# Final stage: token tile 0's output normalisation and shift moved from the vector engine to the tensor and scalar engines

A Trainium2 kernel in raw Bass, reviewed for correctness before it was run.

## The reference

~~~python
import jax, jax.numpy as jnp
from jax import lax
import numpy as np
D_MODEL = 2048
BATCH = 1
SEQ = 256
DEPTH = 1
CHUNK = 64
MIX_WIDTH = D_MODEL
RET_HEADS = 4
RET_DIM = MIX_WIDTH // 2 // RET_HEADS
RET_WIDTH = RET_HEADS * RET_DIM
ATT_Q_HEADS = 16
ATT_KV_HEADS = 2
ATT_GROUP = ATT_Q_HEADS // ATT_KV_HEADS
ATT_DIM = (MIX_WIDTH - RET_WIDTH) // ATT_Q_HEADS
ATT_WIDTH = ATT_Q_HEADS * ATT_DIM
ATT_KV_WIDTH = ATT_KV_HEADS * ATT_DIM
WINDOW = 128
WINDOW_CHUNKS = WINDOW // CHUNK
D_FF = 5632
CONV_WIDTH = 3
RET_ROT_BASE = 10000.0
EPS = 1e-6
IN_WIDTH = 4 * RET_WIDTH + ATT_WIDTH + 2 * ATT_KV_WIDTH
N_MOD = 6
kernel_name = "hybrid_retention_swa_convglu_adaln"
def rms_norm(x, g):
    xf = x.astype(jnp.float32)
    y = xf * lax.rsqrt(jnp.mean(xf * xf, axis=-1, keepdims=True) + EPS)
    return (y * g.astype(jnp.float32)).astype(x.dtype)
def modulate(h, shift, scale):
    return h * (1.0 + scale[:, None, :]) + shift[:, None, :]
def rotate_pairs(x, cos, sin):
    x1 = x[..., 0::2]
    x2 = x[..., 1::2]
    c = cos[None, :, None, :].astype(x.dtype)
    s = sin[None, :, None, :].astype(x.dtype)
    return jnp.stack([x1 * c - x2 * s, x1 * s + x2 * c], axis=-1).reshape(x.shape)
def retention(q, k, v, g):
    B, S, _ = q.shape
    NC = S // CHUNK
    q = q.reshape(B, S, RET_HEADS, RET_DIM)
    k = k.reshape(B, S, RET_HEADS, RET_DIM)
    v = v.reshape(B, S, RET_HEADS, RET_DIM)
    pos = jnp.arange(S, dtype=jnp.float32)
    freq = RET_ROT_BASE ** (-jnp.linspace(0.0, 1.0, RET_DIM // 2, dtype=jnp.float32))
    ang = pos[:, None] * freq[None, :]
    cos, sin = jnp.cos(ang), jnp.sin(ang)
    q = rotate_pairs(q, cos, sin)
    k = rotate_pairs(k, cos, sin) * (RET_DIM ** -0.5)
    log_gamma = jnp.log(1.0 - 2.0 ** (-5.0 - jnp.arange(RET_HEADS, dtype=jnp.float32)))
    idx = jnp.arange(CHUNK, dtype=jnp.float32)
    intra_decay = jnp.exp(log_gamma[:, None, None] * jnp.abs(idx[:, None] - idx[None, :]))
    k_decay = jnp.exp(log_gamma[:, None] * (CHUNK - 1 - idx)[None, :])
    q_decay = jnp.exp(log_gamma[:, None] * (idx + 1.0)[None, :])
    chunk_decay = jnp.exp(log_gamma * CHUNK)
    qc = q.reshape(B, NC, CHUNK, RET_HEADS, RET_DIM)
    kc = k.reshape(B, NC, CHUNK, RET_HEADS, RET_DIM)
    vc = v.reshape(B, NC, CHUNK, RET_HEADS, RET_DIM)
    scores = jnp.einsum('bnchd,bnmhd->bnhcm', qc, kc) * intra_decay
    intra = jnp.einsum('bnhcm,bnmhe->bnche', scores, vc)
    def step(state, inp):
        qn, kn, vn = inp
        cross = jnp.einsum('bchd,hc,bhde->bche', qn, q_decay, state)
        kv = jnp.einsum('bchd,hc,bche->bhde', kn, k_decay, vn)
        state = state * chunk_decay[None, :, None, None] + kv
        return state, cross
    state0 = jnp.zeros((B, RET_HEADS, RET_DIM, RET_DIM), jnp.float32)
    xs = (jnp.moveaxis(qc, 1, 0), jnp.moveaxis(kc, 1, 0), jnp.moveaxis(vc, 1, 0))
    _, cross = lax.scan(step, state0, xs)
    o = intra.astype(jnp.float32) + jnp.moveaxis(cross, 0, 1)
    o = o.reshape(B, S, RET_HEADS, RET_DIM)
    o = o * lax.rsqrt(jnp.mean(o * o, axis=-1, keepdims=True) + EPS)
    o = o.reshape(B, S, RET_WIDTH).astype(g.dtype)
    return jax.nn.silu(g) * o
def shift_chunks(t, s):
    if s == 0:
        return t
    return jnp.concatenate([jnp.zeros_like(t[:, :s]), t[:, :-s]], axis=1)
def window_sink_attention(q, k, v, sinks):
    B, S, _ = q.shape
    NC = S // CHUNK
    qc = q.reshape(B, NC, CHUNK, ATT_KV_HEADS, ATT_GROUP, ATT_DIM) * (ATT_DIM ** -0.5)
    kc = k.reshape(B, NC, CHUNK, ATT_KV_HEADS, ATT_DIM)
    vc = v.reshape(B, NC, CHUNK, ATT_KV_HEADS, ATT_DIM)
    shifts = list(range(WINDOW_CHUNKS - 1, -1, -1))
    kw = jnp.concatenate([shift_chunks(kc, s) for s in shifts], axis=2)
    vw = jnp.concatenate([shift_chunks(vc, s) for s in shifts], axis=2)
    key_shift = jnp.repeat(jnp.array(shifts, jnp.int32), CHUNK)
    valid = (jnp.arange(NC, dtype=jnp.int32)[:, None] - key_shift[None, :]) >= 0
    s = jnp.einsum('bncKgd,bnmKd->bnKgcm', qc, kw).astype(jnp.float32)
    s = jnp.where(valid[None, :, None, None, None, :], s, -jnp.inf)
    sink = sinks.astype(jnp.float32).reshape(ATT_KV_HEADS, ATT_GROUP)[None, None, :, :, None, None]
    m = jnp.maximum(jnp.max(s, axis=-1, keepdims=True), sink)
    p = jnp.exp(s - m)
    denom = jnp.sum(p, axis=-1, keepdims=True) + jnp.exp(sink - m)
    p = (p / denom).astype(v.dtype)
    o = jnp.einsum('bnKgcm,bnmKd->bncKgd', p, vw)
    return o.reshape(B, S, ATT_WIDTH)
def conv_glu(h, w_up, w_conv, b_conv, w_down):
    u = h @ w_up
    a, b = jnp.split(u, 2, axis=-1)
    a = lax.conv_general_dilated(
        a, w_conv[:, None, :], window_strides=(1,), padding=[(CONV_WIDTH - 1, 0)],
        dimension_numbers=('NWC', 'WIO', 'NWC'), feature_group_count=D_FF) + b_conv
    return (jax.nn.silu(a) * b) @ w_down
def setup_inputs(seed: int = 0) -> dict:
    key = jax.random.key(seed)
    ks = jax.random.split(key, 20)
    f32 = jnp.float32
    n = lambda k, shape, s: jax.random.normal(k, shape, f32) * s
    return {
        "x": n(ks[0], (BATCH, SEQ, D_MODEL), 1.0),
        "c": n(ks[1], (BATCH, D_MODEL), 1.0),
        "w_ada": n(ks[2], (DEPTH, D_MODEL, N_MOD * D_MODEL), 0.5 * D_MODEL ** -0.5),
        "b_ada": n(ks[3], (DEPTH, N_MOD * D_MODEL), 0.02),
        "g_mix": 1.0 + n(ks[4], (DEPTH, D_MODEL), 0.05),
        "w_in": n(ks[5], (DEPTH, D_MODEL, IN_WIDTH), D_MODEL ** -0.5),
        "b_in": n(ks[6], (DEPTH, IN_WIDTH), 0.02),
        "sinks": n(ks[7], (DEPTH, ATT_Q_HEADS), 1.0),
        "w_out": n(ks[8], (DEPTH, MIX_WIDTH, D_MODEL), MIX_WIDTH ** -0.5),
        "g_ffn": 1.0 + n(ks[9], (DEPTH, D_MODEL), 0.05),
        "w_up": n(ks[10], (DEPTH, D_MODEL, 2 * D_FF), D_MODEL ** -0.5),
        "w_conv": n(ks[11], (DEPTH, CONV_WIDTH, D_FF), CONV_WIDTH ** -0.5),
        "b_conv": n(ks[12], (DEPTH, D_FF), 0.02),
        "w_down": n(ks[13], (DEPTH, D_FF, D_MODEL), D_FF ** -0.5),
        "w_final_ada": n(ks[14], (D_MODEL, 2 * D_MODEL), 0.5 * D_MODEL ** -0.5),
        "b_final_ada": n(ks[15], (2 * D_MODEL,), 0.02),
        "g_final": 1.0 + n(ks[16], (D_MODEL,), 0.05),
    }
def reference(x, c, w_ada, b_ada, g_mix, w_in, b_in, sinks, w_out, g_ffn,
              w_up, w_conv, b_conv, w_down, w_final_ada, b_final_ada, g_final):
    split_at = [RET_WIDTH, 2 * RET_WIDTH, 3 * RET_WIDTH, 4 * RET_WIDTH,
                4 * RET_WIDTH + ATT_WIDTH, 4 * RET_WIDTH + ATT_WIDTH + ATT_KV_WIDTH]
    c_act = jax.nn.silu(c)
    for l in range(DEPTH):
        mod = c_act @ w_ada[l] + b_ada[l]
        sh1, sc1, gt1, sh2, sc2, gt2 = jnp.split(mod, N_MOD, axis=-1)
        h = modulate(rms_norm(x, g_mix[l]), sh1, sc1)
        proj = h @ w_in[l] + b_in[l]
        rq, rk, rv, rg, aq, ak, av = jnp.split(proj, split_at, axis=-1)
        ret = retention(rq, rk, rv, rg).astype(x.dtype)
        att = window_sink_attention(aq, ak, av, sinks[l])
        mix = jnp.concatenate([ret, att], axis=-1) @ w_out[l]
        x = x + gt1[:, None, :] * mix
        h = modulate(rms_norm(x, g_ffn[l]), sh2, sc2)
        x = x + gt2[:, None, :] * conv_glu(h, w_up[l], w_conv[l], b_conv[l], w_down[l])
    fmod = c_act @ w_final_ada + b_final_ada
    f_shift, f_scale = jnp.split(fmod, 2, axis=-1)
    return modulate(rms_norm(x, g_final), f_shift, f_scale)
_drawn_inputs = setup_inputs
def setup_inputs(seed=0):
    import zlib
    import numpy as np
    out = dict(_drawn_inputs(seed))
    spreads = {}
    factors = {'g_mix': 4.289, 'b_in': 6.597, 'sinks': 8.0, 'g_ffn': 3.695, 'b_conv': 8.0}
    for name, (base, spread) in spreads.items():
        noise = np.random.default_rng([zlib.crc32(name.encode()), seed]).standard_normal(out[name].shape)
        drawn = base * np.exp(spread * noise) if base else spread * noise
        out[name] = __import__('jax').numpy.asarray(drawn.astype(out[name].dtype))
    for name, factor in factors.items():
        out[name] = (out[name] * factor).astype(out[name].dtype)
    return out
~~~

## The kernel before

This version passed the check below.

Parts that the change does not touch are left out, as marked.

~~~python
from contextlib import ExitStack
import numpy as np
import concourse.bass as bass
from concourse import mybir
F32 = mybir.dt.float32
F32R = mybir.dt.float32r
ALU = mybir.AluOpType
ACT = mybir.ActivationFunctionType
P = 128
D, S, FF = 2048, 256, 5632
CHUNK = 64
KT = D // P
TT = S // P
RH, RD = 4, 256
AH, AKV, AD = 16, 2, 64
FT = FF // P
EPS = 1e-6
GW = 1024
RING = 4
COL_RQ, COL_RK, COL_RV, COL_RG, COL_AQ, COL_AK = (i * GW for i in range(6))
AKV_W = 2 * AKV * AD
AK_TILES = GW // AKV_W
FRONT = 6
FRONT_START = (0, FRONT, 2 * FRONT, 3 * FRONT + 2)
AQ_STEPS = [FRONT_START[k // 4] + (0, 1, 3, 4)[k % 4] for k in range(KT)]
RQA_STEPS = [FRONT_START[r // 2] + (2, 5)[r % 2] for r in range(KT // 2)]
AK_STEPS = (3 * FRONT, 3 * FRONT + 1, 4 * FRONT + 2, 4 * FRONT + 3)
STEP_RQB = 4 * FRONT + 4
STEP_RK, STEP_RV, STEP_RG, STEP_WO0, STEP_WO1, STEP_UP = (STEP_RQB + KT // 2 + KT * i for i in range(6))
HEAD_BANK = (5, 6, 7, 4)
UG = FF // (GW // 4)
STEP_DN = STEP_UP + UG * KT // 2
STEPS = STEP_DN + 2 * FT
LOOP = 8
Y_PARTS = ((0, 0, GW), (0, GW, D), (1, 0, GW), (1, GW, GW + 512), (1, GW + 512, D))
ADA_PAIRS = 4
JOB_SH2, JOB_SC2, JOB_GT1, JOB_GT2, JOB_FSC, JOB_FSH = 4, 6, 8, 10, 12, 14
JOBS = 16
JOB_DVE = JOB_SH2 + 1
PE_SLOTS = (7, 8)
PAIR_AT = (3, 7, 11, 15, 19, 23, 27, 31)
AQ_BANK, AK_BANK, ADA_BANK = (0, 1, 2, 4), 3, (3, 7, 3, 7, 3)
def build(nc, x, c, w_ada, b_ada, g_mix, w_in, b_in, sinks, w_out, g_ffn, w_up, w_conv, b_conv,
          w_down, w_final_ada, b_final_ada, g_final, rot, decay, masks, eye, out):
    ctx = ExitStack()
    with ctx:
        def sb(name, shape, dt=F32):
            return ctx.enter_context(nc.sbuf_tensor(name, shape, dt))
        def sem(name):
            return ctx.enter_context(nc.semaphore(name))
# ... lines 51 to 79 left out
        p0, p1 = probs[:, :, 0:P], probs[:, :, P:2 * P]
        dec = arena[:, 3328:4864].rearrange("p (h k) -> p h k", k=384)
        sT = arena[:, 4864:6400].rearrange("p (h k) -> p h k", k=384)
        rows = arena[:, 3328:3328 + 4 * 256].rearrange("p (i n) -> p i n", n=256)
        qT = arena[:, 6400:8448].rearrange("p (h e s) -> p h e s", e=2, s=S)
        kT = arena[:, 8448:10496].rearrange("p (h e s) -> p h e s", e=2, s=S)
        ada_more = [arena[:, c:c + GW] for c in (0, GW, 4352, 4352 + GW, 10880)]
        xT = arena[:, 6400:10496].rearrange("p (k s) -> p k s", s=S)
        mask = arena[:, 10496:10752]
        pT = probs
        avT = arena[:, 12032:12032 + S]
        mod_tmp = arena[:, 11520:12032].rearrange("p (i s) -> p i s", s=S)
        rot_tmp = xb[:, 0, :].rearrange("p (i h s) -> p i h s", i=2, s=S)
        v_sb = xb[:, 0, :].rearrange("p (t e) -> p t e", t=TT)
        g_sb = gate[:, :].rearrange("p (t e) -> p t e", t=TT)
        xn1 = raw[:, 2:4, :]
        xn = arena[:, 0:4096].rearrange("p (t n) -> p t n", t=TT)
        actT = arena[:, 0:FT * S]
        glu_tmp = arena[:, FT * S:FT * S + 4 * S].rearrange("p (i s) -> p i s", s=S)
        glu_in = gate[:, 0:4 * S].rearrange("p (i s) -> p i s", s=S)
        g_fin = acc[:, 2:4, :].rearrange("p a n -> p (a n)")
        x_gain = arena[:, 0:D].rearrange("p (t n) -> p t n", t=TT)
        res1_tmp, res2_tmp = (a.rearrange("p i s -> p (i s)") for a in (mod_tmp, glu_tmp[:, 0:2, :]))
        ps = ctx.enter_context(nc.psum_tensor("ps", [P, 8, 512], F32))
        x_in = sem("x_in")
        rows_in = sem("rows_in")
        const_in = sem("const_in")
        late_in = sem("late_in")
        cact_in = sem("cact_in")
        x_again = sem("x_again")
        dec_in = sem("dec_in")
        gfin_in = sem("gfin_in")
        stored = sem("stored")
        raw_in = [sem(f"raw_in{i}") for i in range(RING)]
        ada_in = [sem(f"ada_in{i}") for i in range(2 * RING + 1)]
        bias_in = sem("bias_in")
        hi_ready = sem("hi_ready")
        lo_ready = sem("lo_ready")
        step_done = sem("step_done")
        acc_zero = sem("acc_zero")
        ada_acc = sem("ada_acc")
        ada_pe = sem("ada_pe")
        ada_rows = sem("ada_rows")
# ... lines 123 to 166 left out
        gt_ready = sem("gt_ready")
        x1_part = sem("x1_part")
        x1_ssq = sem("x1_ssq")
        var_ready = sem("var_ready")
        root_ready = sem("root_ready")
        rstd_ready = sem("rstd_ready")
        xn2_ready = sem("xn2_ready")
        xn2_ps = sem("xn2_ps")
        glu_part = sem("glu_part")
        glu_sum = sem("glu_sum")
        glu_lin = sem("glu_lin")
        glu_conv = sem("glu_conv")
        glu_silu = sem("glu_silu")
        glu_done = sem("glu_done")
        x2_part = sem("x2_part")
        x2_ssq = sem("x2_ssq")
        fsc_ps = sem("fsc_ps")
        fin_scale = sem("fin_scale")
        x_scaled = sem("x_scaled")
        fsh_ps = sem("fsh_ps")
        y_ready = sem("y_ready")
        dve_link = sem("dve_link")
        block = ctx.enter_context(nc.Block())
        def raw_slot(step):
            return step // 2 % RING
        def raw_of(step):
            return raw[:, raw_slot(step), step % 2 * GW:(step % 2 + 1) * GW]
        def raw_value(step):
            chunks = range(raw_slot(step), step // 2 + 1, RING)
            return sum(32 if STEP_UP <= 2 * chunk < STEP_DN or 2 * chunk < STEP_RQB else 16 for chunk in chunks)
        def rows_before(job):
            return KT * job - KT * JOB_DVE
        def bias_value(job):
            return 32 * (job + 1) if type(job) is int and job <= JOB_SH2 else 16 * job + 16 * (JOB_DVE + 1)
        PAIRS = KT // 2
        def ada_slot(job, k):
            return k % (2 * RING) if job < JOB_SH2 else PE_SLOTS[k % 2] if job == JOB_SH2 else k % RING
        def ada_of_slot(slot):
            return ada_raw[:, slot, :] if slot < RING else ada_more[slot - RING]
        def ada_value(job, k):
            if job < JOB_SH2:
                return 16 * (2 * job + k // 8 + 1)
            if job == JOB_SH2:
                return 16 * (2 * JOB_SH2 * (1 - k % 2) + k // 2 + 1)
            return 16 * (4 * job - 2 * JOB_DVE - 2 + k // RING + 1)
        def x_bank(b):
            return (0, 1, 2, 4, 5, 6, 0, 1)[b]
        def acc_of(job):
            return job % 4 if job < JOB_GT2 else (job - JOB_GT2) % 4
        def x_gained(n):
            t, b = (n % 4) // 2, n % 2
            cb = slice(GW + b * 512, GW + (b + 1) * 512)
# ... lines 219 to 225 left out
        H_ATT, H_RET, H_UP, H_ACT = KT, KT + 4, KT + 8, 2 * KT + 8
        @block.sync
        def _(sp):
            def load(chunk, src, k=2):
                if chunk >= RING:
                    sp.wait_ge(lo_ready, 2 * (chunk - RING + 1))
# ... lines 232 to 234 left out
            for t in range(TT):
                sp.dma_start(xb[:, t, :], xin[:, t, :]).then_inc(x_in, 16)
            sp.dma_start(ident[:, :], eye[:, :]).then_inc(rows_in, 16)
            sp.dma_start(rows[0:KT, 0, 0:P], g_mix[0].rearrange("(k p) -> k p", p=P)).then_inc(rows_in, 16)
            sp.dma_start(rows[KT:2 * KT, 0, 0:P], g_ffn[0].rearrange("(k p) -> k p", p=P)).then_inc(rows_in, 16)
# ... lines 240 to 244 left out
            sp.dma_start(rows[2 * FT:2 * FT + 10, 2, 0:P],
                         b_in[0, COL_AQ:COL_AK + AKV_W].rearrange("(k p) -> k p", p=P)).then_inc(rows_in, 16)
            sp.dma_start(rows[0:8, 3, :], b_in[0, 0:2 * GW].rearrange("(k p) -> k p", p=RD)).then_inc(rows_in, 16)
            w_in_k = w_in[0].rearrange("(k p) n -> p k n", p=P)
            def load_step(step, src, k):
                if step % 2 == 0 and step >= 2 * RING:
                    sp.wait_ge(lo_ready, step - 2 * RING + 2)
                sp.dma_start(raw_of(step).rearrange("p (k n) -> p k n", k=k), src).then_inc(raw_in[raw_slot(step)], 16)
            for step in range(STEP_RQB):
                if step < 3 * FRONT:
# ... lines 255 to 300 left out
                                     w_up_k[:, 4 * i:4 * i + 4, b, bass.ds(g * 256, 256)]).then_inc(raw_in[slot], 16)
            w_dn_k = w_down[0].rearrange("(k p) n -> p k n", p=P)
            def down_turn(turn, k0, group, slots):
                for n, i in enumerate(slots):
                    sp.wait_ge(lo_ready, turn * LOOP + (STEP_DN - LOOP + 2 * (i + 1)))
                    slot = raw_slot(STEP_DN + 2 * i)
                    sp.dma_start(raw[:, slot, :].rearrange("p (k n) -> p k n", k=2),
                                 w_dn_k[:, bass.ds(k0 + 2 * n, 2), group * GW:(group + 1) * GW])\
                        .then_inc(raw_in[slot], 16)
            with sp.Fori(0, 5) as turn:
                down_turn(turn, turn * LOOP, 0, range(4))
            down_turn(5, 40, 0, range(2))
            down_turn(5, 0, 1, range(2, 4))
            with sp.Fori(6, 8) as turn:
                down_turn(turn, turn * LOOP - FT, 1, range(4))
            with sp.Fori(8, 10) as turn:
                down_turn(turn, turn * LOOP - FT, 1, range(4))
            sp.wait_ge(fsc_ps, 4)
            sp.dma_start(g_fin, g_final.rearrange("(a n) -> a n", a=1).broadcast_to([P, D])).then_inc(gfin_in, 16)
            down_turn(10, 10 * LOOP - FT, 1, range(4))
            yout = out[0].rearrange("(t p) n -> p t n", p=P)
            for n, (t, c0, c1) in enumerate(Y_PARTS):
                sp.wait_ge(y_ready, n + 1)
                sp.dma_start(yout[:, t, c0:c1], xb[:, t, c0:c1]).then_inc(stored, 16)
            sp.wait_ge(stored, 16 * len(Y_PARTS))
        @block.gpsimd
        def _(pool):
            ada_k = w_ada[0].rearrange("(p k) n -> p k n", k=KT)
            ada_2k = w_ada[0, :, 0:2 * D].rearrange("(p k) (s n) -> p k s n", k=KT, s=2)
            fin_k = w_final_ada.rearrange("(p k) n -> p k n", k=KT)
            def column(job):
                if job < JOB_SH2:
                    return job * 512
                part = {JOB_SH2: 3 * D, JOB_SC2: 4 * D, JOB_GT1: 2 * D, JOB_GT2: 5 * D, JOB_FSC: D, JOB_FSH: 0}
                return part[job - job % 2] + (job % 2) * GW
            def start_acc(job):
                a, col = acc[:, acc_of(job), :], column(job)
                before = [j for j in range(job) if acc_of(j) == acc_of(job)]
                if before and before[-1] < JOB_GT1:
                    pool.wait_ge(ada_red, before[-1] + 1)
                elif before:
                    pool.wait_ge(gt_ps, 2 * (before[-1] - JOB_GT1 + 1))
                nc.gpsimd.memset(a, 0.0).then_inc(acc_zero, 1)
                pool.wait_ge(acc_zero, job + 1)
# ... lines 345 to 348 left out
                elif job < JOB_FSC:
                    pool.dma_start(a[0:1, :], b_ada[0:1, col:col + GW]).then_inc(bias_in, 16)
                else:
                    pool.dma_start(a[0:1, :], b_final_ada[col:col + GW].rearrange("(a n) -> a n", a=1)).then_inc(bias_in, 16)
            def load_unit(job, k, slot):
                col, dst = column(job), ada_of_slot(slot).rearrange("p (a n) -> p a n", a=1)
# ... lines 355 to 357 left out
                else:
                    src = (ada_k if job < JOB_FSC else fin_k)[:, bass.ds(k, 1), col:col + GW]
                pool.dma_start(dst, src).then_inc(ada_in[slot], 16)
            def eight_units(job, turn):
                for i in range(2 * RING):
# ... lines 363 to 389 left out
            start_acc(0)
            nc.gpsimd.memset(ones[:, :], 1.0).then_inc(ones_ready, 1)
            nc.gpsimd.memset(pick[:, :], 0.0).then_inc(ones_ready, 1)
            pool.wait_ge(ones_ready, 2)
# ... lines 394 to 422 left out
            for n in (4, 5, 6):
                pool.wait_ge(x2_part, n + 1)
                nc.gpsimd.tensor_tensor(*x_gained(n), ALU.mult).then_inc(x_scaled, 1)
        @block.scalar
        def _(act):
            def hi(step):
                act.wait_ge(raw_in[raw_slot(step)], raw_value(step))
                if step >= RING:
                    act.wait_ge(step_done, step - RING + 1)
                nc.scalar.activation(whi[:, step % RING, :], raw_of(step), ACT.Copy).then_inc(hi_ready, 1)
            def hi_turn(i, step0, steps):
                if i % 2 == 0:
                    act.wait_ge(raw_in[raw_slot(step0 + i)], steps * (4 if step0 < STEP_DN else 2) + raw_value(step0 + i))
                act.wait_ge(step_done, steps + (step0 + i - RING + 1))
                nc.scalar.activation(whi[:, i % RING, :], raw_of(step0 + i),
                                     ACT.Copy).then_inc(hi_ready, 1)
            def hi_group(step0, start=0, stop=KT):
                for step in range(step0 + start, step0 + stop):
                    hi(step)
            def modulate(k, kind, src, tmp_base, h_base):
                if k >= 2:
                    act.wait_ge(hlo_ready, h_base + k - 1)
                nc.scalar.activation(mod_tmp[:, k % 2, :], src, ACT.Identity, scale=mod_col[:, kind, k:k + 1],
                                     bias=mod_col[:, kind + 1, k:k + 1]).then_inc(tmp_ready, 1)
                act.wait_ge(tmp_ready, tmp_base + k + 1)
                nc.scalar.activation(hhi[:, k, :], mod_tmp[:, k % 2, :], ACT.Copy).then_inc(hhi_ready, 1)
            def root(n, width):
                act.wait_ge(var_ready, n)
                nc.scalar.activation(rstd[:, 0:width], rstd[:, 0:width], ACT.Sqrt).then_inc(rstd_ready, 1)
            def token_root(t, part_ready, done):
                act.wait_ge(var_ready, part_ready)
# ... lines 454 to 460 left out
            act.wait_ge(cact_ready, 1)
            nc.scalar.activation(c_pad[:, :, 0], c_act[:, :], ACT.Copy).then_inc(cact_ready, 1)
            act.wait_ge(x_in, 32)
            sink = arena[:, 6400:8448]
            for t in range(TT):
                if t:
                    act.wait_ge(ssq_ready, t)
                nc.scalar.activation(sink, xb[:, t, :], ACT.Square, accum_out=ssq[:, t:t + 1]).then_inc(ssq_ready, 1)
            root(1, TT)
            for b in range(0, 8, 2):
# ... lines 471 to 571 left out
            for i in range(KT):
# ... lines 573 to 583 left out
                if i == 2:
                    act.dma_start(xb[:, 0, :], x[0, 0:P, :]).then_inc(x_again, 16)
            def gate_out(n, blocks, bank0):
                for i, b in enumerate(blocks):
                    act.wait_ge(gt_ps, n + i + 1)
                    nc.scalar.activation(gate[:, b * 512:(b + 1) * 512], ps[:, bank0 + i, :], ACT.Copy).then_inc(gt_ready, 1)
            def gate_halves(n, blocks, bank):
                for i, b in enumerate(blocks):
                    for half in range(2):
                        if half == 0:
                            act.wait_ge(gt_ps, n + i + 1)
                        to, src = (slice(j * (P // 2), (j + 1) * (P // 2)) for j in (half, i))
                        nc.scalar.activation(gate[to, b * 512:(b + 1) * 512], ps[src, bank, :], ACT.Copy).then_inc(gt_ready, 1)
            def squares(n, part, done, sink):
                act.wait_ge(part, n + 1)
# ... lines 599 to 626 left out
            def glu_parts(group, banks):
                for i in range(2):
                    if i == 0:
                        act.wait_ge(step_done, group * LOOP + (STEP_UP + LOOP))
                        act.wait_ge(glu_done, group * 2)
                    nc.scalar.activation(glu_in[:, 2 * i:2 * i + 2, :], banks(i)[:, :, S:2 * S], ACT.Copy).then_inc(glu_part, 1)
            def glu_linear(m, group):
                act.wait_ge(glu_sum, group * 2 + 2)
# ... lines 635 to 655 left out
            up_group(UG - 2, lambda i: ps[:, 2 * i:2 * i + 2, :])
            def down_turn(turn, tile0, tile_of=None, beside=None):
                for i in range(LOOP):
                    hi_turn(i, STEP_DN, turn * LOOP)
                    tile = tile0 + i if tile_of is None else tile_of(i)
                    nc.scalar.activation(hhi[:, i, :], actT[:, bass.ds(tile * S, S)], ACT.Copy).then_inc(hhi_ready, 1)
                    if beside and i % 2:
                        beside(i // 2)
            act.wait_ge(glu_done, FT - 2)
            down_turn(0, 0)
            glu_parts(UG - 1, lambda i: ps[:, 4 + 2 * i:6 + 2 * i, :])
            for m in range(2):
                glu_linear(m, UG - 1)
            for m in range(2):
                glu_act(m, UG - 1)
            down_turn(1, LOOP)
            down_turn(2, 2 * LOOP)
            gate_halves(4, (0, 1), 4)
            down_turn(3, 3 * LOOP)
            gate_halves(6, (2, 3), 5)
            down_turn(4, 4 * LOOP)
            act.wait_ge(glu_done, FT)
            down_turn(5, 0, lambda i: 40 + i if i < 4 else i - 4)
            down_turn(6, 4)
            sink = glu_tmp[:, 2:4, :].rearrange("p i s -> p (i s)")
            down_turn(7, 7 * LOOP - FT)
            down_turn(8, 8 * LOOP - FT, beside=lambda n: squares(n, x2_part, x2_ssq, sink))
            nc.scalar.activation(rstd[:, 7:8], ssq[:, 8:9], ACT.Sqrt)
            with act.Fori(9, 11) as turn:
                down_turn(turn, turn * LOOP - FT)
            for n in range(4, 8):
                squares(n, x2_part, x2_ssq, sink)
                if n % 2:
                    token_root(n // 2 - 2, n // 2 + 3, x2_ssq)
        @block.vector
        def _(dve):
            links = [0]
            def link(ins):
                links[0] += 1
                ins.then_inc(dve_link, 1)
                dve.wait_ge(dve_link, links[0])
            def lo(step):
                dve.wait_ge(hi_ready, step + 1)
                nc.vector.tensor_tensor(wlo[:, step % RING, :], raw_of(step), whi[:, step % RING, :],
                                        ALU.subtract).then_inc(lo_ready, 1)
            def lo_turn(i, step0, steps):
                dve.wait_ge(hi_ready, steps + (step0 + i + 1))
                nc.vector.tensor_tensor(wlo[:, i % RING, :], raw_of(step0 + i),
                                        whi[:, i % RING, :], ALU.subtract).then_inc(lo_ready, 1)
            def ada_row(a, w, c_col):
                nc.vector.scalar_tensor_tensor(a, w, c_col, a, ALU.mult, ALU.add).then_inc(ada_acc, 1)
            def ada(job, k):
                if k == 0:
                    dve.wait_ge(bias_in, bias_value(job))
                dve.wait_ge(ada_in[ada_slot(job, k)], ada_value(job, k))
                if rows_before(job) + k:
                    dve.wait_ge(ada_acc, rows_before(job) + k)
                ada_row(acc[:, acc_of(job), :], ada_of_slot(ada_slot(job, k)), c_act[:, k:k + 1])
            def pe_rows(job):
                dve.wait_ge(bias_in, bias_value(job))
                dve.wait_ge(ada_pe, PAIRS * (job + 1))
                a = acc[:, acc_of(job), 0:512]
                nc.vector.tensor_tensor(a, ps[:, ADA_BANK[job], :], a, ALU.add).then_inc(ada_rows, 1)
            def ada_turn(job, buf, turn, i):
                if i == 0:
# ... lines 721 to 739 left out
            def h_lo(k, base):
                dve.wait_ge(hhi_ready, base + k + 1)
                return nc.vector.tensor_tensor(hlo[:, k, :], mod_tmp[:, k % 2, :], hhi[:, k, :],
                                               ALU.subtract).then_inc(hlo_ready, 1)
            def rstd_of(dst, src, n):
                link(nc.vector.tensor_scalar(dst, src, 1.0 / n, EPS, ALU.mult, ALU.add))
                nc.vector.reciprocal(dst, dst).then_inc(var_ready, 1)
            dve.wait_ge(ssq_ready, 2)
            rstd_of(rstd[:, 0:2], ssq[:, 0:2], D)
            dve.wait_ge(rstd_ready, 1)
            for t in range(TT):
                nc.vector.tensor_scalar(xn1[:, t, :], xb[:, t, :], rstd[:, t:t + 1], None, ALU.mult).then_inc(xn_ready, 1)
            dve.wait_ge(cact_ready, 2)
            for b in (1, 3, 5, 7):
# ... lines 754 to 757 left out
            for dst, col, count in ((g_col[:, :, :].rearrange("p i k -> p (i k)"), 0, 2 * KT), (conv_col[:, :], 32, 2 * FT),
                                    (conv_col2[:, :], 128, 2 * FT + 10),
                                    (rqk_col[:, :, :].rearrange("p e h -> p (e h)"), 256, 16)):
                nc.vector.tensor_copy(dst, ps[:, 4, col:col + count]).then_inc(cols_ready, 1)
            dve.wait_ge(cols_ready, 4)
            def unit(n):
# ... lines 764 to 778 left out
            def values_out():
# ... lines 780 to 782 left out
                nc.vector.tensor_copy(av[2], ps[:, 2, 2 * P:3 * P]).then_inc(av_ready, 1)
            def rotate(dst, raw_done, n, i):
                ev, od = dst[:, :, 0, :], dst[:, :, 1, :]
                cos, sin = (cs[:, j:j + 1, :].broadcast_to([P, RH, S]) for j in range(2))
# ... lines 787 to 806 left out
            def scores_out(batch, i):
                t, cols = i % 2, slice(i % 2 * P, (i % 2 + 1) * P)
                dve.wait_ge(sc_ps, 8 * (4 * batch + i // 4 + 1))
                nc.vector.tensor_tensor_reduce((p0, p1)[t][:, i // 2, :], ps[:, i // 2 % 3, cols], mask[:, cols], 1.0, -3e38,
                                               ALU.add, ALU.max, smx[:, 0, i:i + 1]).then_inc(sc_done, 1)
            def maxima(batch):
                dve.wait_ge(sc_done, 16 * batch + 16)
# ... lines 814 to 816 left out
                link(nc.vector.scalar_tensor_tensor(pair(1), pair(0), AD ** -0.5, sk, ALU.mult, ALU.max))
                nc.vector.tensor_scalar(smx[:, 2, :], smx[:, 1, :], -1.0, None, ALU.mult).then_inc(nm_ready, 1)
                nc.vector.tensor_tensor(pair(4), sk, pair(1), ALU.subtract).then_inc(nm_ready, 1)
            def denominators(batch):
# ... lines 821 to 906 left out
            GT1_READY, GT2_READY = (2, 4, 5, 6), (8, 10, 12, 14)
            def residual(n, bank0, part, gt_of, res_tmp):
                t, b = (n % 4) // 2, 2 * (n // 4) + n % 2
                dve.wait_ge(gt_ready, gt_of[b])
                link(nc.vector.tensor_tensor(res_tmp, ps[:, bank0 + n % 4, :], gate[:, b * 512:(b + 1) * 512], ALU.mult))
                xs = xb[:, t, b * 512:(b + 1) * 512]
                nc.vector.tensor_tensor(xs, xs, res_tmp, ALU.add).then_inc(part, 1)
                dve.wait_ge(part, n + 1)
            dve.wait_ge(x_again, 16)
# ... lines 916 to 922 left out
            def token_part(t, done):
# ... lines 924 to 926 left out
                link(nc.vector.tensor_tensor(part, a, b, ALU.add))
                nc.vector.scalar_tensor_tensor(part, part, EPS, c, ALU.add, ALU.add).then_inc(var_ready, 1)
            def token_rstd(t, before):
                dve.wait_ge(root_ready, before + t + 1)
                nc.vector.reciprocal(rstd[:, t:t + 1], rstd[:, t:t + 1]).then_inc(rstd_ready, 1)
            def x_norm(t, b):
                dve.wait_ge(rstd_ready, 3 + t)
                cb = slice(b * 512, (b + 1) * 512)
                nc.vector.tensor_scalar(xn[:, t, cb], xb[:, t, cb], rstd[:, t:t + 1], None, ALU.mult).then_inc(xn2_ready, 1)
            for n in (4, 5):
                dve.wait_ge(out_ps, n - 3)
                residual(n, 4, x1_part, GT1_READY, res1_tmp)
            token_part(0, x1_ssq)
            token_rstd(0, 0)
            x_norm(0, 0)
            x_norm(0, 1)
            dve.wait_ge(out_ps, 3)
            residual(6, 4, x1_part, GT1_READY, res1_tmp)
            dve.wait_ge(step_done, STEP_UP)
# ... lines 946 to 965 left out
            def glu_sums(group, banks):
                for i in range(2):
                    dve.wait_ge(glu_part, group * 2 + (i + 1))
                    part = glu_in[:, 2 * i:2 * i + 2, :]
                    nc.vector.tensor_tensor(part, banks(i)[:, :, 0:S], part, ALU.add).then_inc(glu_sum, 1)
            def taps(m, group):
                dve.wait_ge(glu_lin, group * 2 + (m + 1))
                for d in (1, 2):
                    if d == 2:
                        dve.wait_ge(glu_conv, group * 4 + (2 * m + 1))
                    nc.vector.scalar_tensor_tensor(glu_tmp[:, m, d:S], glu_in[:, m, 0:S - d],
                                                   conv_col[:, bass.ds(group * 2 + (m + (2 - d) * FT), 1)],
                                                   glu_tmp[:, m, d:S], ALU.mult, ALU.add).then_inc(glu_conv, 1)
            def glu_product(m, group):
                dve.wait_ge(glu_sum, group * 2 + 3)
                dve.wait_ge(glu_silu, group * 2 + (m + 1))
                nc.vector.tensor_tensor(actT[:, bass.ds(group * (2 * S) + m * S, S)], glu_tmp[:, m, :], glu_in[:, 2 + m, :],
                                        ALU.mult).then_inc(glu_done, 1)
            def up_group(group, banks, ada_of=None):
                for i in range(LOOP):
                    lo_turn(i, STEP_UP + LOOP, group * LOOP)
# ... lines 987 to 1005 left out
            up_group(UG - 2, lambda i: ps[:, 2 * i:2 * i + 2, :])
            def down_turn(turn, ada_of=None, ada_at=range(1, LOOP, 2)):
                for i in range(LOOP):
                    dve.wait_ge(hhi_ready, turn * LOOP + (H_ACT + i + 1))
# ... lines 1010 to 1031 left out
            down_turn(6, lambda i: ada_turn(JOB_FSH + 1, 1, 0, i))
            down_group[0] = 1
            dve.wait_ge(step_done, STEP_DN + FT)
            down_turn(7, lambda n: residual(n, 0, x2_part, GT2_READY, res2_tmp))
            down_turn(8, lambda i: ada_turn(JOB_FSH + 1, 1, 1 + i // RING, i % RING), range(LOOP))
            down_turn(9, lambda i: ada_turn(JOB_FSH + 1, 1, 3, i))
            def final_gains(part):
                if part < 2:
                    for b in (2 * part, 2 * part + 1):
                        dve.wait_ge(gfin_in, 16)
                        dve.wait_ge(fsc_ps, b + 1)
                        g = g_fin[:, b * 512:(b + 1) * 512]
                        nc.vector.scalar_tensor_tensor(g, ps[:, b, :], 1.0, g, ALU.add, ALU.mult).then_inc(fin_scale, 1)
                else:
                    t = part - 2
                    dve.wait_ge(x2_ssq, 4)
                    dve.wait_ge(fin_scale, 2)
                    nc.vector.tensor_tensor(xb[:, t, 0:GW], xb[:, t, 0:GW], g_fin[:, 0:GW], ALU.mult).then_inc(x_scaled, 1)
            down_turn(10, final_gains, (0, 1, 3, 5))
            def y_out(n):
                t, c0, c1 = Y_PARTS[n]
                dve.wait_ge(rstd_ready, 5 + t)
                dve.wait_ge(fsh_ps, 2 + 2 * (c0 // GW))
                if c0 == 0:
                    dve.wait_ge(x_scaled, 2)
                    src = xb[:, t, 0:GW]
                else:
                    dve.wait_ge(x_scaled, 4 + 2 * t)
                    src = x_gain[:, t, c0 - GW:c1 - GW]
                src, dst = (a.rearrange("p (b n) -> p b n", n=512) for a in (src, xb[:, t, c0:c1]))
                nc.vector.scalar_tensor_tensor(dst, src, rstd[:, t:t + 1], ps[:, c0 // 512:c1 // 512, :],
                                               ALU.mult, ALU.add).then_inc(y_ready, 1)
            dve.wait_ge(fin_scale, 4)
            for n in (4, 5):
                dve.wait_ge(out_ps, n)
                residual(n, 4, x2_part, GT2_READY, res2_tmp)
            token_part(0, x2_ssq)
            token_rstd(0, 2)
            y_out(0)
            y_out(1)
            dve.wait_ge(out_ps, 6)
            residual(6, 4, x2_part, GT2_READY, res2_tmp)
            dve.wait_ge(step_done, STEPS)
            residual(7, 4, x2_part, GT2_READY, res2_tmp)
            nc.vector.tensor_tensor(*x_gained(7), ALU.mult).then_inc(x_scaled, 1)
            token_part(1, x2_ssq)
            token_rstd(1, 2)
            for n in (2, 3, 4):
                y_out(n)
        @block.tensor
        def _(pe):
            def passes(out_ap, lhs, rhs, start, skip):
                nc.tensor.matmul(out_ap, lhs[0], rhs[0], start=start, stop=False, skip_group_check=skip)
                nc.tensor.matmul(out_ap, lhs[0], rhs[1], start=False, stop=False, skip_group_check=skip)
                return nc.tensor.matmul(out_ap, lhs[1], rhs[0], start=False, stop=True, skip_group_check=skip)
            def columns(slot, k, start, bank_of, cols=None, order=range(4), free=None):
                for b in order:
                    if free and free[b]:
                        pe.wait_ge(*free[b])
                    for m in (2 * b, 2 * b + 1):
                        c0 = cols(m) if cols else slice(m * P, (m + 1) * P)
                        last = passes(bank_of(b)[:, (m % 2) * S:(m % 2 + 1) * S],
                                      (whi[:, slot, c0], wlo[:, slot, c0]), (hhi[:, k, :], hlo[:, k, :]),
                                      start and m % 2 == 0, True)
                last.then_inc(step_done, 1)
            def column_pairs(slot, k0, start, bank_of):
# ... lines 1098 to 1108 left out
                last.then_inc(step_done, 1)
            def tokens(slot, k, start, bank0, order=range(4), free=None):
                for n in order:
                    if free and free[n]:
# ... lines 1113 to 1117 left out
                last.then_inc(step_done, 1)
            def last_tokens(step0, k0, bank0, h_base=None, between=None):
                order = [(n, i) for n in (0, 1) for i in range(3)] + [(0, 3), (1, 3)] + [(n, i) for n in (2, 3) for i in range(4)]
                for n, i in order:
# ... lines 1122 to 1131 left out
                    elif i == 3:
                        last.then_inc(out_ps, 1)
                    if (n, i) == (0, 3) and between:
                        between()
# ... lines 1136 to 1147 left out
            def sum_rows(job, bank0, done):
                pe.wait_ge(ada_acc, rows_before(job + 1))
                for b in range(2):
                    nc.tensor.matmul(ps[:, bank0 + b, :], ones[:, :], acc[:, acc_of(job), b * 512:(b + 1) * 512],
                                     start=True, stop=True).then_inc(done, 1)
            def sum_rows_halves(job, bank):
                pe.wait_ge(ada_acc, rows_before(job + 1))
# ... lines 1155 to 1193 left out
            for col, n, src in ((0, 2 * KT, rows[0:2 * KT, 0, 0:P]), (32, 2 * FT, rows[0:2 * FT, 1, 0:P]),
                                (128, 2 * FT + 10, rows[0:2 * FT + 10, 2, 0:P]), (256, 8, rows[0:8, 3, 0:RD:2]),
                                (264, 8, rows[0:8, 3, 1:RD:2])):
                nc.tensor.transpose(ps[:, 4, col:col + n], src, ident[0:n, 0:n]).then_inc(cols_ps, 1)
            def keys_values(n):
                if n == 0:
# ... lines 1200 to 1212 left out
            def split_dims(m):
                return slice((m // 2) * RD + m % 2, (m // 2 + 1) * RD, 2)
            def two_heads(step, k0, heads, free=None):
                pe.wait_ge(lo_ready, step + 1)
                slot = step % RING
# ... lines 1218 to 1421 left out
            pe.wait_ge(glu_done, FT)
            sum_rows_halves(JOB_GT2, 4)
            down_turn(2, None, lambda i: 0)
            sum_rows_halves(JOB_GT2 + 1, 5)
            with pe.Fori(3, 5) as turn:
                down_turn(turn, None, lambda i: 0)
            pe.wait_ge(gt_ready, 14)
            down_turn(5, 4, lambda i: 0 if i < 4 else 4)
            down_turn(6, None, lambda i: 4)
            down_turn(7, None, lambda i: 4)
            pe.wait_ge(x2_part, 4)
            sum_rows(JOB_FSC, 0, fsc_ps)
            down_turn(8, None, lambda i: 4)
            sum_rows(JOB_FSC + 1, 2, fsc_ps)
            down_turn(9, None, lambda i: 4)
            down_turn(10, None, lambda i: 4, LOOP - 5)
            pe.wait_ge(fin_scale, 4)
            sum_rows(JOB_FSH, 0, fsh_ps)
            down_turn(10, None, lambda i: 4, LOOP - 4, LOOP - 5)
            sum_rows(JOB_FSH + 1, 2, fsh_ps)
            last_tokens(STEPS - 4, LOOP - 4, 4, 11 * LOOP - 4 + H_ACT)
_INS = ["x", "c", "w_ada", "b_ada", "g_mix", "w_in", "b_in", "sinks", "w_out", "g_ffn", "w_up", "w_conv", "b_conv",
        "w_down", "w_final_ada", "b_final_ada", "g_final"]
def _constants():
    f32 = np.float32
    freq = f32(10000.0) ** -np.linspace(0.0, 1.0, RD // 2, dtype=f32)
    angle = (freq[:, None] * np.arange(S, dtype=f32)[None, :]).astype(np.float64)
    rot = np.stack([np.cos(angle), np.sin(angle)], axis=1).astype(f32)
    pos = np.arange(S)
    gap = np.abs(pos[None, :] - pos[:, None])
    seen = (pos[None, :] // CHUNK) >= (pos[:, None] // CHUNK)
    decay = np.zeros((P, RH, 384))
    for h in range(RH):
        d = np.where(seen, (1.0 - 2.0 ** (-5.0 - h)) ** gap, 0.0) * RD ** -0.5
        decay[:, h, 0:S] = d[0:P]
        decay[:, h, S:] = d[P:, P:]
    behind = (pos[:, None] // CHUNK) - (pos[None, :] // CHUNK)
    hidden = np.where((behind >= 0) & (behind < 2), 0.0, -1e30)
    masks = np.concatenate([hidden[0:P, 0:P], hidden[P:, :]], axis=1)
    return {"rot": rot, "decay": decay.astype(f32), "masks": masks.astype(f32), "eye": np.eye(P, dtype=f32)}
def kernel(**inputs):
    import concourse.bacc as bacc
    from concourse.bass_utils import run_bass_kernel_spmd
# ... lines 1465 to 1467 left out
    for name, a in given.items():
        arrays[f"in_{name}"] = a
        args.append(nc.dram_tensor(f"in_{name}", a.shape, mybir.dt.from_np(a.dtype), kind="ExternalInput").ap())
    args.append(nc.dram_tensor("out_y", (1, S, D), F32, kind="ExternalOutput").ap())
# ... lines 1472 to 1475 left out
~~~

## The change

The change shortens the tail after the last down-projection steps by taking the output work of token tile 0 off the vector engine. The tensor engine accumulates `diag(rstd) @ gained_x` onto the final shift row already summed in PSUM, and the scalar engine copies the four finished banks into `xb` for the store. The shift for the first 1024 columns is also copied to SBUF as `fsh_row`, so the vector engine can finish token tile 1 after banks 0 and 1 are reused. `fsh_row` and `diag` take space in `acc` rows 2 and 3, and new semaphores carry the handoffs.

~~~diff
--- before.py
+++ after.py
@@ -97,8 +97,9 @@
         actT = arena[:, 0:FT * S]
         glu_tmp = arena[:, FT * S:FT * S + 4 * S].rearrange("p (i s) -> p i s", s=S)
         glu_in = gate[:, 0:4 * S].rearrange("p (i s) -> p i s", s=S)
         g_fin = acc[:, 2:4, :].rearrange("p a n -> p (a n)")
+        fsh_row, diag = acc[:, 2, :], acc[:, 3, 0:P]
         x_gain = arena[:, 0:D].rearrange("p (t n) -> p t n", t=TT)
         res1_tmp, res2_tmp = (a.rearrange("p i s -> p (i s)") for a in (mod_tmp, glu_tmp[:, 0:2, :]))
         ps = ctx.enter_context(nc.psum_tensor("ps", [P, 8, 512], F32))
         x_in = sem("x_in")
@@ -184,8 +185,13 @@
         fin_scale = sem("fin_scale")
         x_scaled = sem("x_scaled")
         fsh_ps = sem("fsh_ps")
         y_ready = sem("y_ready")
+        y_ps = sem("y_ps")
+        y_act = sem("y_act")
+        fsh_ready = sem("fsh_ready")
+        diag_ready = sem("diag_ready")
+        x_last = sem("x_last")
         dve_link = sem("dve_link")
         block = ctx.enter_context(nc.Block())
         def raw_slot(step):
             return step // 2 % RING
@@ -318,10 +324,14 @@
             sp.wait_ge(fsc_ps, 4)
             sp.dma_start(g_fin, g_final.rearrange("(a n) -> a n", a=1).broadcast_to([P, D])).then_inc(gfin_in, 16)
             down_turn(10, 10 * LOOP - FT, 1, range(4))
             yout = out[0].rearrange("(t p) n -> p t n", p=P)
-            for n, (t, c0, c1) in enumerate(Y_PARTS):
-                sp.wait_ge(y_ready, n + 1)
+            for n in (0, 2, 1, 3, 4):
+                t, c0, c1 = Y_PARTS[n]
+                if t == 0:
+                    sp.wait_ge(y_act, 2 * n + 2)
+                else:
+                    sp.wait_ge(y_ready, n - 1)
                 sp.dma_start(yout[:, t, c0:c1], xb[:, t, c0:c1]).then_inc(stored, 16)
             sp.wait_ge(stored, 16 * len(Y_PARTS))
         @block.gpsimd
         def _(pool):
@@ -682,12 +692,19 @@
             down_turn(8, 8 * LOOP - FT, beside=lambda n: squares(n, x2_part, x2_ssq, sink))
             nc.scalar.activation(rstd[:, 7:8], ssq[:, 8:9], ACT.Sqrt)
             with act.Fori(9, 11) as turn:
                 down_turn(turn, turn * LOOP - FT)
+            act.wait_ge(fsc_ps, 4)
+            for b in range(2):
+                act.wait_ge(fsh_ps, b + 1)
+                nc.scalar.activation(fsh_row[:, b * 512:(b + 1) * 512], ps[:, b, :], ACT.Copy).then_inc(fsh_ready, 1)
             for n in range(4, 8):
                 squares(n, x2_part, x2_ssq, sink)
                 if n % 2:
                     token_root(n // 2 - 2, n // 2 + 3, x2_ssq)
+            for b in range(4):
+                act.wait_ge(y_ps, b + 1)
+                nc.scalar.activation(xb[:, 0, b * 512:(b + 1) * 512], ps[:, b if b < 2 else b + 2, :], ACT.Copy).then_inc(y_act, 1)
         @block.vector
         def _(dve):
             links = [0]
             def link(ins):
@@ -1049,32 +1066,32 @@
                     nc.vector.tensor_tensor(xb[:, t, 0:GW], xb[:, t, 0:GW], g_fin[:, 0:GW], ALU.mult).then_inc(x_scaled, 1)
             down_turn(10, final_gains, (0, 1, 3, 5))
             def y_out(n):
                 t, c0, c1 = Y_PARTS[n]
-                dve.wait_ge(rstd_ready, 5 + t)
-                dve.wait_ge(fsh_ps, 2 + 2 * (c0 // GW))
+                dve.wait_ge(rstd_ready, 6)
                 if c0 == 0:
                     dve.wait_ge(x_scaled, 2)
-                    src = xb[:, t, 0:GW]
-                else:
-                    dve.wait_ge(x_scaled, 4 + 2 * t)
-                    src = x_gain[:, t, c0 - GW:c1 - GW]
-                src, dst = (a.rearrange("p (b n) -> p b n", n=512) for a in (src, xb[:, t, c0:c1]))
-                nc.vector.scalar_tensor_tensor(dst, src, rstd[:, t:t + 1], ps[:, c0 // 512:c1 // 512, :],
-                                               ALU.mult, ALU.add).then_inc(y_ready, 1)
+                    dve.wait_ge(fsh_ready, 2)
+                    nc.vector.scalar_tensor_tensor(xb[:, t, 0:GW], xb[:, t, 0:GW], rstd[:, t:t + 1], fsh_row,
+                                                   ALU.mult, ALU.add).then_inc(y_ready, 1)
+                    return
+                dve.wait_ge(fsh_ps, 4)
+                dve.wait_ge(x_scaled, 5)
+                dve.wait_ge(x_last, 1)
+                nc.vector.scalar_tensor_tensor(xb[:, t, c0:c1], x_gain[:, t, c0 - GW:c1 - GW], rstd[:, t:t + 1],
+                                               ps[:, c0 // 512, :], ALU.mult, ALU.add).then_inc(y_ready, 1)
             dve.wait_ge(fin_scale, 4)
-            for n in (4, 5):
+            for n in (4, 5, 6):
                 dve.wait_ge(out_ps, n)
                 residual(n, 4, x2_part, GT2_READY, res2_tmp)
             token_part(0, x2_ssq)
             token_rstd(0, 2)
-            y_out(0)
-            y_out(1)
-            dve.wait_ge(out_ps, 6)
-            residual(6, 4, x2_part, GT2_READY, res2_tmp)
+            dve.wait_ge(rstd_ready, 5)
+            dve.wait_ge(fsc_ps, 4)
+            nc.vector.tensor_scalar(diag, ident[:, :], rstd[:, 0:1], None, ALU.mult).then_inc(diag_ready, 1)
             dve.wait_ge(step_done, STEPS)
             residual(7, 4, x2_part, GT2_READY, res2_tmp)
-            nc.vector.tensor_tensor(*x_gained(7), ALU.mult).then_inc(x_scaled, 1)
+            nc.vector.tensor_tensor(*x_gained(7), ALU.mult).then_inc(x_last, 1)
             token_part(1, x2_ssq)
             token_rstd(1, 2)
             for n in (2, 3, 4):
                 y_out(n)
@@ -1439,8 +1456,19 @@
             sum_rows(JOB_FSH, 0, fsh_ps)
             down_turn(10, None, lambda i: 4, LOOP - 4, LOOP - 5)
             sum_rows(JOB_FSH + 1, 2, fsh_ps)
             last_tokens(STEPS - 4, LOOP - 4, 4, 11 * LOOP - 4 + H_ACT)
+            pe.wait_ge(x2_part, 6)
+            for b in range(2):
+                nc.tensor.matmul(ps[:, 4 + b, :], ones[:, :], acc[:, acc_of(JOB_FSH + 1), b * 512:(b + 1) * 512],
+                                 start=True, stop=False, skip_group_check=True)
+            pe.wait_ge(diag_ready, 1)
+            pe.wait_ge(fsh_ready, 2)
+            pe.wait_ge(x_scaled, 4)
+            for b in range(4):
+                src = xb[:, 0, b * 512:(b + 1) * 512] if b < 2 else x_gain[:, 0, (b - 2) * 512:(b - 1) * 512]
+                nc.tensor.matmul(ps[:, b if b < 2 else b + 2, :], diag, src, start=False, stop=True,
+                                 skip_group_check=True).then_inc(y_ps, 1)
 _INS = ["x", "c", "w_ada", "b_ada", "g_mix", "w_in", "b_in", "sinks", "w_out", "g_ffn", "w_up", "w_conv", "b_conv",
         "w_down", "w_final_ada", "b_final_ada", "g_final"]
 def _constants():
     f32 = np.float32
~~~

## The check

The check is the build for the chip, then a run in the instruction-level simulator with its race detector on. The run must end, and the outputs must be finite and agree with the reference within bounds. The ways it can end:

A. it passes
B. a data race: two accesses to the same memory (SBUF, PSUM or DRAM) that nothing orders, a PSUM bank conflict among them
C. a semaphore race: a wait that different increments can meet, or an increment or clear that is not ordered with a wait and can change what the wait sees
D. deadlock or hang: instructions wait on each other for ever, whether the build finds the cycle, the simulator stops, or the run times out
E. NaN or inf turns up in an output or on the way
F. wrong values: finite, but they differ from the reference by more than the check allows
G. a read of memory that was never written or still holds another tile's data, or an access out of bounds
H. the build refuses the kernel: no space, an operand or instruction that the hardware rules do not allow, or a check of the builder such as low-precision accumulation
I. the chip stops the program with an error

## The review, before the run

**Reused SBUF (least trusted).** `fsh_row, diag = acc[:, 2, :], acc[:, 3, 0:P]` lies on top of `g_fin = acc[:, 2:4, :]`. So `fsh_row` is `g_fin[:, 0:1024]` and `diag` is `g_fin[:, 1024:1152]`. Every reader of those gains must be finished before the new writes.

*`fsh_row`.*
- The last readers are `final_gains(2)` and `final_gains(3)` on the vector engine: `xb[:, t, 0:GW] * g_fin[:, 0:GW]`. They run at i = 3 and i = 5 of turn 10 and raise `x_scaled` to 1 and 2.
- The scalar engine writes after `fsc_ps >= 4` and `fsh_ps >= b + 1`. The tensor engine raises `fsh_ps` after `pe.wait_ge(fin_scale, 4)`, which covers parts 0 and 1 only.
- The other chain is the scalar engine's last `hi_turn` (i = 7). It waits for `step_done >= STEPS - 4`, so step i = 3 is done and the vector engine's `lo` is known only up to i = 3.
- `final_gains(3)` sits at i = 5, so nothing orders its read before the write. The scalar engine never waits on `x_scaled`. The vector engine will usually be ahead in time, but no semaphore says so.

*`diag`.*
- `x_gained(n)` uses `cb = GW + b*512`. For n = 4 and n = 6, b = 0, so the gain operand should be `g_fin[:, 1024:1536]`, which contains `diag`. The return line is not shown, but the gain can hardly come from elsewhere.
- Pool runs n = 6 after `x2_part >= 7`, which `residual(6)` raises. The vector engine then runs `token_part(0)`, `token_rstd(0)`, `rstd_ready >= 5`, `fsc_ps >= 4` and writes `diag`.
- None of the visible waits involves Pool. `x_scaled >= 5` is needed here but first appears later, in `y_out`. A two-input Pool operation over 512 columns takes about 1 µs, comparable to the short chain before `diag`, so real overlap is plausible.
- The `fsc_ps` waits protect the tensor engine's old reads of `acc` rows 2 and 3, not the gain readers.

**Checked and safe.**
- The `g_fin` DMA and the gain writes precede `fsh_row` through `gfin_in`, `fin_scale` and `fsh_ps`.
- Banks 0 and 1: the scalar engine reads them, then the tensor engine accumulates after `fsh_ready >= 2`. `start=False` adds, because `sum_rows` left the written bits set.
- Banks 4 and 5: `pe.wait_ge(x2_part, 6)` covers residuals 4 and 5. The new `start=True` shift sums reset the banks, and `acc` row 1 still holds job 15.
- Banks 2 and 3 keep the shift for token tile 1, and `ps[:, c0 // 512, :]` selects them.
- Matmul sources: `x_scaled >= 4` is two vector increments plus Pool's n = 4 and 5, which covers both halves of tile 0.
- Output overwrite of `xb[:, 0]`: it follows `y_ps >= b + 1`, after the matmul read. For the upper half, Pool's reads are covered through `x_scaled`.
- Store counts: `y_act` reaches 4 and is waited at 2 and 4. `y_ready` reaches 3 and is waited at 1, 2 and 3. `stored` still gets five DMAs.
- `rstd_ready` reaches 5, then 6. `x_last` has one producer, and `x_scaled` ends at 5.
- No cycle: the scalar engine's squares and roots depend on residuals, not on `y_act`. The tensor engine's last waits depend on nothing after it.
- Shapes are [128,128] by [128,512] in fp32, one bank each. The diagonal product plus shift is algebraically right.

A detector that follows semaphore order should report the `acc` overlap even if the numbers come out right.

Chances: A 8%, B 84%, C 2%, D 1%, E 0.5%, F 3%, G 0.5%, H 1%, I 0%.

Forecast: B

## The result

The version failed with a data race.

~~~text
RaceCondition: Single-core race (core 0)
WRITE(acc) without proper synchronization with prior op READ(acc) which is DVE instruction #1041, but this WRITE is only synchronized with DVE instructions through #1035.
Prior Instruction I-4724 : DVE TensorTensor wait:S[fin_scale]>=2 out=[dt.float32@xb_set+2048:[[4096, 128], [1, 1024]]] in=[dt.float32@xb_set+2048:[[4096, 128], [1, 1024]], dt.float32@acc_set+2048:[[4096, 128], [1, 1024]]] op=AluOpType.mult  update:S[x_scaled]++1
Current Instruction I-2781 : ACT Activation wait:S[fsh_ps]>=1 out=[dt.float32@acc_set+2048:[[4096, 128], [1, 512]]] in=[dt.float32@ps_set:[[4096, 128], [1, 512]], 0, 1, 0] func=ActivationFunctionType.Copy  update:S[fsh_ready]++1
~~~

## The repair

A later version passed the same check. Against the failing version:

~~~diff
--- before.py
+++ after.py
@@ -92,19 +92,19 @@
         rot_tmp = xb[:, 0, :].rearrange("p (i h s) -> p i h s", i=2, s=S)
         v_sb = xb[:, 0, :].rearrange("p (t e) -> p t e", t=TT)
         g_sb = gate[:, :].rearrange("p (t e) -> p t e", t=TT)
         xn1 = raw[:, 2:4, :]
         xn = arena[:, 0:4096].rearrange("p (t n) -> p t n", t=TT)
         actT = arena[:, 0:FT * S]
         glu_tmp = arena[:, FT * S:FT * S + 4 * S].rearrange("p (i s) -> p i s", s=S)
         glu_in = gate[:, 0:4 * S].rearrange("p (i s) -> p i s", s=S)
         g_fin = acc[:, 2:4, :].rearrange("p a n -> p (a n)")
-        fsh_row, diag = acc[:, 2, :], acc[:, 3, 0:P]
+        fsh_row, diag = acc[:, 0, :], acc[:, 2, 0:P]
         x_gain = arena[:, 0:D].rearrange("p (t n) -> p t n", t=TT)
         res1_tmp, res2_tmp = (a.rearrange("p i s -> p (i s)") for a in (mod_tmp, glu_tmp[:, 0:2, :]))
         ps = ctx.enter_context(nc.psum_tensor("ps", [P, 8, 512], F32))
         x_in = sem("x_in")
         rows_in = sem("rows_in")
         const_in = sem("const_in")
         late_in = sem("late_in")
         cact_in = sem("cact_in")
         x_again = sem("x_again")
@@ -687,19 +687,18 @@
             act.wait_ge(glu_done, FT)
             down_turn(5, 0, lambda i: 40 + i if i < 4 else i - 4)
             down_turn(6, 4)
             sink = glu_tmp[:, 2:4, :].rearrange("p i s -> p (i s)")
             down_turn(7, 7 * LOOP - FT)
             down_turn(8, 8 * LOOP - FT, beside=lambda n: squares(n, x2_part, x2_ssq, sink))
             nc.scalar.activation(rstd[:, 7:8], ssq[:, 8:9], ACT.Sqrt)
             with act.Fori(9, 11) as turn:
                 down_turn(turn, turn * LOOP - FT)
-            act.wait_ge(fsc_ps, 4)
             for b in range(2):
                 act.wait_ge(fsh_ps, b + 1)
                 nc.scalar.activation(fsh_row[:, b * 512:(b + 1) * 512], ps[:, b, :], ACT.Copy).then_inc(fsh_ready, 1)
             for n in range(4, 8):
                 squares(n, x2_part, x2_ssq, sink)
                 if n % 2:
                     token_root(n // 2 - 2, n // 2 + 3, x2_ssq)
             for b in range(4):
                 act.wait_ge(y_ps, b + 1)
@@ -1080,19 +1079,18 @@
                 nc.vector.scalar_tensor_tensor(xb[:, t, c0:c1], x_gain[:, t, c0 - GW:c1 - GW], rstd[:, t:t + 1],
                                                ps[:, c0 // 512, :], ALU.mult, ALU.add).then_inc(y_ready, 1)
             dve.wait_ge(fin_scale, 4)
             for n in (4, 5, 6):
                 dve.wait_ge(out_ps, n)
                 residual(n, 4, x2_part, GT2_READY, res2_tmp)
             token_part(0, x2_ssq)
             token_rstd(0, 2)
             dve.wait_ge(rstd_ready, 5)
-            dve.wait_ge(fsc_ps, 4)
             nc.vector.tensor_scalar(diag, ident[:, :], rstd[:, 0:1], None, ALU.mult).then_inc(diag_ready, 1)
             dve.wait_ge(step_done, STEPS)
             residual(7, 4, x2_part, GT2_READY, res2_tmp)
             nc.vector.tensor_tensor(*x_gained(7), ALU.mult).then_inc(x_last, 1)
             token_part(1, x2_ssq)
             token_rstd(1, 2)
             for n in (2, 3, 4):
                 y_out(n)
         @block.tensor
~~~

## Which parts matter

Each of these was run through the same check:

- only the part of the repair at lines 101 to 101 (from `fsh_row, diag = acc[:, 2, :], acc[:, 3, 0:P]`) of the failing version: passed the check
- only the part of the repair at lines 696 to 696 (from `act.wait_ge(fsc_ps, 4)`) of the failing version: failed with a data race, as before
- only the part of the repair at lines 1089 to 1089 (from `dve.wait_ge(fsc_ps, 4)`) of the failing version: failed with a data race, as before

## Why

**The overlap.** `g_fin = acc[:, 2:4, :]` holds the final gains until the end. The change put `fsh_row, diag = acc[:, 2, :], acc[:, 3, 0:P]` on the same bytes: `fsh_row` is `g_fin[:, 0:1024]` and `diag` is `g_fin[:, 1024:1152]`. The earlier version reused neither in its printed lines.

**The two instructions in the message.** The prior one waits on `fin_scale`, raises `x_scaled`, works on `xb_set+2048` (token tile 1, columns 0 to 1023) and reads 1024 elements at `acc_set+2048`. That is `final_gains(3)`: `xb[:, t, 0:GW] * g_fin[:, 0:GW]` with t = 1. The current one is the scalar engine's first `fsh_row` copy, 512 columns at the same `acc_set+2048`.

**What the scalar engine knows of the vector engine at that point.**
- `fsh_ps >= 1`: the tensor engine has passed `pe.wait_ge(fin_scale, 4)`, so parts 0 and 1 are done. It had also run the steps of turn 10 before the split at `LOOP - 5`.
- The last `hi_turn` (turn 10, i = 7) waits for `step_done` at 80 + STEP_DN + 7 - 4 + 1 = STEP_DN + 84 = STEPS - 4. Step i = 3 is then done, and so are the vector operations that fed it.
- `act.wait_ge(fsc_ps, 4)` adds nothing. That semaphore reaches 4 before turn 9, when the old sums in `acc` rows 2 and 3 had been read. It says nothing about readers of the gains loaded afterwards.

`final_gains` has positions `(0, 1, 3, 5)`, so part 3 belongs to i = 5, beyond what is known. The numbers in the message fit. Suppose #1035 is the last operand operation of i = 3, and each i has two such operations with the gain work after them. Then part 2 is #1036, i = 4 takes #1037 and #1038, i = 5 takes #1039 and #1040, and part 3 is #1041. The body of that loop is left out above, so this count is a fit, not a proof. By it part 2 would be unordered too.

**The repair.** The line `fsh_row, diag = acc[:, 0, :], acc[:, 2, 0:P]` decides: alone it passed.
- `acc_of(JOB_FSH)` is (14 - 10) % 4 = 0. Row 0 is the source of the sums into banks 0 and 1, and matmul b reads columns `b * 512:(b + 1) * 512` and then raises `fsh_ps`. The existing wait for `fsh_ps >= b + 1` therefore proves that the last reader of exactly those bytes is done. The accumulating vector writes lie behind the tensor engine's wait on `ada_acc`.
- `diag` now lies in `g_fin[:, 0:128]`. Its last readers, parts 2 and 3, are on the vector engine, which also writes `diag`, later in program order and behind its own wait for `rstd_ready >= 5`, a count that its reciprocal in `token_rstd(0, 2)` raises after those reads.

This is a cure: each buffer now has an order against its old readers.

The two removed `fsc_ps` waits have nothing to do with the fault. Removing either one alone left the race. They were redundant: the vector engine already waits for `fsc_ps` up to 4 in `final_gains(1)`, and the tensor engine raises `fsh_ps` only after that sum in its own order.

**Not settled.** The old place of `diag` was probably a second race. Pool's `x_gained` works on columns from GW on, and no printed wait orders Pool's n = 6 before the `diag` write. Its operands are left out above, the message names only `fsh_row`, and the deciding line moves both. Moving `fsh_row` alone: not run.

## On a chip

The fault is real on a chip: the Trainium skill's architecture overview says engines run in parallel, tied only by semaphores, and that unsynchronised access to the same memory is a real hazard. If both scalar copies land first, `xb[:, 1, 0:1024]` is multiplied by shift values instead of gains, so part of token tile 1 is wrong with no error; this consequence rests on the code. How often the timing would allow it is not shown, since the vector engine has a few instructions of work to finish while the scalar engine completes its last steps.

## The review in hindsight

The review was right in letter and in mechanism. The deciding step was to ask who last reads the bytes under `fsh_row`, and then to turn the scalar engine's waits into a position in the vector engine's stream: `STEPS - 4` gives i = 3, while `final_gains(3)` sits at i = 5. The reported pair is exactly that read and that write.

It also read the `fsc_ps` waits correctly, as guarding the earlier use of rows 2 and 3, and the partial runs agree: dropping either wait changed nothing.

Its second suspicion, `diag` against Pool's n = 6, is neither confirmed nor refuted by the runs. The review said that the gain operand was inferred from a line not shown.

## What to carry to other kernels

When scratch space is placed over a buffer that has had several lives, list the readers of its latest contents, and find for each the semaphore that proves it has finished. A wait that guarded an earlier life of the same bytes, as `fsc_ps` did here, does not by itself order later readers. Convert every indirect wait, such as a step counter, into the last instruction of the other engine that it covers, and compare that with the reader's position. A candidate place for scratch is a buffer whose last reader already raises the semaphore that the writer waits on, with its other readers and writers checked the same way; here the line that moved `fsh_row` to such a row, and `diag` to bytes last read by its own writing engine, passed.
